# A change to a kernel

A Trainium2 kernel in Tile for eight cores. Each change is traced through the code before it is run; then its result is given, and at the end why.

## The inputs

From the reference program:

~~~python
D_MODEL = 1024
BATCH = 1
SEQ = 256
DEPTH = 1
D_MIX = D_MODEL
CONV_WIDTH = D_MIX // 2
CONV_GROUPS = 8
CONV_K = 3
GLA_WIDTH = D_MIX - CONV_WIDTH
GLA_HEADS = 4
GLA_DV = GLA_WIDTH // GLA_HEADS
GLA_DK = GLA_DV // 2
GLA_RANK = 16
GLA_NORMALIZER = 16.0
GLA_CHUNK = 64
N_EXPERTS = 32
TOP_K = 4
D_FF = D_MODEL
SWIGLU_LIMIT = 7.0
SWIGLU_ALPHA = 1.702
MOE_BLOCK = 256
RMS_EPS = 1e-5
D_IN = 3 * CONV_WIDTH + 2 * GLA_HEADS * GLA_DK + 2 * GLA_WIDTH + GLA_RANK
kernel_name = "hybrid_conv_gla_moe_block"
_drawn_inputs = setup_float32
def setup_float32(seed: int = 0) -> dict:
    key = jax.random.key(0)
    ks = jax.random.split(key, 17)
    f32 = jnp.float32
    def nrm(k, shape, scale):
        return jax.random.normal(k, shape, f32) * scale
    return {
        "x": nrm(ks[0], (BATCH, SEQ, D_MODEL), 1.0),
        "norm_mix_g": 1.0 + nrm(ks[1], (DEPTH, D_MODEL), 0.02),
        "w_in": nrm(ks[2], (DEPTH, D_MODEL, D_IN), D_MODEL ** -0.5),
        "conv_w": nrm(ks[3], (DEPTH, CONV_K, CONV_WIDTH), CONV_K ** -0.5),
        "w_gk_up": nrm(ks[4], (DEPTH, GLA_RANK, GLA_HEADS * GLA_DK), GLA_RANK ** -0.5),
        "b_gk_up": nrm(ks[5], (DEPTH, GLA_HEADS * GLA_DK), 0.1),
        "gla_norm_g": 1.0 + nrm(ks[6], (DEPTH, GLA_DV), 0.02),
        "w_out": nrm(ks[7], (DEPTH, D_MIX, D_MODEL), D_MIX ** -0.5),
        "norm_ffn_g": 1.0 + nrm(ks[8], (DEPTH, D_MODEL), 0.02),
        "w_router": nrm(ks[9], (DEPTH, D_MODEL, N_EXPERTS), D_MODEL ** -0.5),
        "b_router": nrm(ks[10], (DEPTH, N_EXPERTS), 0.01),
        "w_gate_up": nrm(ks[11], (DEPTH, N_EXPERTS, D_MODEL, 2 * D_FF), D_MODEL ** -0.5),
        "b_gate_up": nrm(ks[12], (DEPTH, N_EXPERTS, 2 * D_FF), 0.02),
        "w_down": nrm(ks[13], (DEPTH, N_EXPERTS, D_FF, D_MODEL), D_FF ** -0.5),
        "b_down": nrm(ks[14], (DEPTH, N_EXPERTS, D_MODEL), 0.02),
        "norm_final_g": 1.0 + nrm(ks[15], (D_MODEL,), 0.02),
    }
def setup_float32(seed=0):
    import zlib
    import numpy as np
    out = dict(_drawn_inputs(seed))
    spreads = {}
    factors = {'gla_norm_g': 3.248,
     'b_router': 2.917,
     'b_gate_up': 6.225,
     'b_down': 7.204,
     'norm_final_g': 2.868}
    for name, (base, spread) in spreads.items():
        noise = np.random.default_rng([zlib.crc32(name.encode()), seed]).standard_normal(out[name].shape)
        drawn = base * np.exp(spread * noise) if base else spread * noise
        out[name] = jnp.asarray(drawn.astype(out[name].dtype))
    for name, factor in factors.items():
        out[name] = (out[name] * factor).astype(out[name].dtype)
    return out
def setup_inputs():
    return {k: jnp.asarray(v).astype(jnp.bfloat16) for k, v in setup_float32(0).items()}
~~~

## The kernel

This version passes the check below. Lines that stand in the diff are not repeated here, as marked.

~~~python
# ... lines 1 to 5 stand in the diff
ALU = mybir.AluOpType
ACT = mybir.ActivationFunctionType
AX = mybir.AxisListType
EPS = 1e-5
GROUPS = [list(range(8))]
C = 64
def input_shard_spec():
    r8 = ("core_a", "core_b", "hbm")
    return {
        "conv_w": (None, None, r8),
        "w_gk_up": (None, None, ("core_a", "core_b")),
        "b_gk_up": (None, ("core_a", "core_b")),
        "gla_norm_g": (None, "hbm"),
        "w_gate_up": (None, r8, None, None),
        "b_gate_up": (None, r8, None),
        "w_down": (None, r8, None, None),
        "b_down": (None, r8, None),
    }
def kernel(tc, ins, outs):
# ... lines 25 to 30 stand in the diff
    x_d = ins["x"][0]
    out_d = outs[0][0]
    def dep(a, b):
# ... lines 34 to 70 stand in the diff
        xown = T("xown", [32, 1024], BF)
# ... lines 72 to 88 stand in the diff
            d = nc.sync.dma_start(out=out, in_=in_)
            if len(stream) >= 3:
                dep(d, stream[-3])
# ... lines 92 to 122 stand in the diff
        mc16 = T("mc16", [128, 128])
        G.tensor_scalar(mc16[:], mc[:], 1.0 / 16, None, ALU.mult)
        ms16 = T("ms16", [128, 128])
        G.affine_select(out=ms16[:], in_=ones_f[:], pattern=[[-1, 128]], compare_op=ALU.is_gt, fill=0.0, base=0, channel_multiplier=1)
# ... lines 127 to 133 stand in the diff
        io_s = T("io_s", [128, C])
        G.iota(io_s[:], pattern=[[1, C]], base=0, channel_multiplier=0, allow_small_or_imprecise_dtypes=True)
        ek_f = T("ek_f", [128, 16])
        V.tensor_reduce(ek_f[:], ident_f[:].rearrange("k (r m) -> k m r", r=8), axis=AX.X, op=ALU.add)
        ej = T("ej", [128, 2, 32], BF)
# ... lines 139 to 178 stand in the diff
                PE.matmul(p[0:m, :], wi[:, dt, c0:c0 + m], hT[:, dt, :], start=dt == 0, stop=dt == 7)
            return p
# ... lines 181 to 187 stand in the diff
        for j in range(2):
            PE.matmul(gg_ps[:, j, :], gkl[0:17, j * 128:(j + 1) * 128], wup[:], start=True, stop=True)
        la_a = T("la_a", [128, 2, 64])
        S.activation(la_a[:], gg_ps[:], ACT.Abs)
        la_m = T("la_m", [128, 2, 64])
        V.tensor_scalar(la_m[:], gg_ps[:], 0.0, None, ALU.min)
        S.activation(la_a[:], la_a[:], ACT.Exp, scale=-1.0)
        S.activation(la_a[:], la_a[:], ACT.Ln, bias=1.0)
        la = T("la", [128, 2, 128])
# ... lines 197 to 252 stand in the diff
            intra.append(PE.matmul(o_ps[:, j * 128:(j + 1) * 128], vt[:, j, :], sT[:, j, :], start=j == 0, stop=False, skip_group_check=True))
# ... lines 254 to 288 stand in the diff
                p = ps([128, 512])
# ... lines 290 to 296 stand in the diff
                cc.wait_inc(sem, inc, acquire=[dst])
            def ag(dst, src, sem):
# ... lines 299 to 305 stand in the diff
                cs = slice(h * 512, (h + 1) * 512)
                PE.matmul(p[:], ident[0:32, 0:32], xown[:, cs], start=True, stop=False)
                for j in range(2):
                    PE.matmul(p[:], ej[:, j, :], rx[:, j, cs], start=False, stop=j == 1)
                S.activation(junk[0:32, cs], p[:], ACT.Square, accum_out=ss2[:, h:h + 1])
                V.tensor_copy(x1[:, cs], p[:])
            r2 = T("r2", [32, 1])
            V.tensor_tensor(r2[:], ss2[:, 0:1], ss2[:, 1:2], ALU.add)
            V.tensor_scalar(r2[:], r2[:], 1.0 / 1024, EPS, ALU.mult, ALU.add)
            G.tensor_tensor(r2[:], r2[:], mhalf[:], ALU.pow)
            hx = T("hx", [32, 1056], BF)
            wrg = T("wrg", [128, 8, 32])
            for dt in range(8):
                G.tensor_scalar(wrg[:, dt, :], wr_b[:, dt, :], vecT[:, 8 + dt:9 + dt], None, ALU.mult)
            x1t_ps = ps([128, 8, 32])
            for dt in range(8):
                PE.transpose(x1t_ps[:, dt, :], x1[:, dt * 128:(dt + 1) * 128], ident_f[0:32, 0:32])
            x1t = T("x1t", [128, 8, 32])
            S.copy(x1t[:], x1t_ps[:])
            V.scalar_tensor_tensor(hx[:, 0:1024], x1[:], r2[:], gffb[:], ALU.mult, ALU.mult)
            lg_ps = ps([32, 32])
            for dt in range(8):
                PE.matmul(lg_ps[:], x1t[:, dt, :], wrg[:, dt, :], start=dt == 0, stop=dt == 7)
            lg = T("lg", [32, 32])
            V.scalar_tensor_tensor(lg[:], lg_ps[:], r2[:], brb[:], ALU.mult, ALU.add)
            mx, mi = T("mx", [32, 8]), T("mi", [32, 8], U32)
            V.max(mx[:], lg[:])
            V.max_index(mi[:], mx[:], lg[:])
            mif = T("mif", [32, 4])
            V.tensor_copy(mif[:], mi[:, 0:4])
            nm = T("nm", [32, 1])
            V.tensor_scalar(nm[:], mx[:, 0:1], -1.0, None, ALU.mult)
            ex, es = T("ex", [32, 4]), T("es", [32, 1])
            S.activation(ex[:], mx[:, 0:4], ACT.Exp, bias=nm[:], accum_out=es[:])
            V.reciprocal(es[:], es[:])
            V.tensor_scalar(ex[:], ex[:], es[:], None, ALU.mult)
            eq = T("eq", [32, 4, 32])
            V.tensor_tensor(eq[:], io_s[0:32, 0:32].unsqueeze(1).to_broadcast([32, 4, 32]), mif[:].unsqueeze(2).to_broadcast([32, 4, 32]), ALU.is_equal)
            V.tensor_tensor(eq[:], eq[:], ex[:].unsqueeze(2).to_broadcast([32, 4, 32]), ALU.mult)
            gsum = T("gsum", [32, 32])
            V.tensor_reduce(gsum[:], eq[:].rearrange("p k e -> p e k"), axis=AX.X, op=ALU.add)
            V.tensor_copy(hx[:, 1024:1056], gsum[:])
            ag(hall[:], hx[:], cc.sems[1])
            gf = T("gf", [128, 2, 4])
            V.tensor_copy(gf[:], hall[:, :, bass.ds(1024 + 4 * pid_v, 4)])
            mk = T("mk", [128, 2, 4], BF)
# ... lines 352 to 358 stand in the diff
            V.tensor_tensor(po[:], po[:], pos_ps[:], ALU.add)
            sel = T("sel", [128, 2, 4, C], BF)
            selg = T("selg", [128, 2, 4, C], BF)
            for j in range(2):
# ... lines 363 to 376 stand in the diff
                for j in range(2):
                    PE.transpose(p[:, st, j * 128:(j + 1) * 128], selg[:, j, 2 * st:2 * st + 2].rearrange("p e s -> p (e s)"), ident[:])
            V.tensor_copy(selT[:], p[:])
# ... lines 380 to 385 stand in the diff
                    PE.matmul(o, bgu[:, ft * 128:(ft + 1) * 128], ind[:, e, :], start=ft % 8 == 0, stop=False, skip_group_check=True)
# ... lines 387 to 393 stand in the diff
                V.tensor_scalar(um, up[:], 7.0, -7.0, ALU.min, ALU.max)
                V.scalar_tensor_tensor(um, um, 1.0, gm, ALU.add, ALU.mult)
# ... lines 396 to 402 stand in the diff
                do = wk.tile([128, 2, 256], BF, name="do")
                for st in range(2):
                    p = ps([128, 256])
                    for h in range(2):
                        e = 2 * st + h
# ... lines 408 to 414 stand in the diff
                    p = ps([128, 256])
                    for st in range(2):
                        PE.matmul(p[:], selT[:, st, j * 128:(j + 1) * 128], do[:, st, :], start=st == 0, stop=st == 1)
# ... lines 418 to 432 stand in the diff
~~~

## The check

Each version is built for the chip and then run in the instruction-level simulator with its race detector on. The run must end, and the outputs must be finite and agree with the reference within bounds. A version can fail by a data race, a semaphore race, a deadlock, NaN or inf, wrong values, a read of memory that it has not written, or a refusal by the build. The simulator fills memory that was never written with NaN and refuses most reads of bytes that still belong to an earlier tile. Tile gives a tile its slot at its first write; tiles of one tag take their slots in the order in which the code first writes them, while other ready work may be reordered; a deadlock over slots is found when the kernel is built.

## Change 1, to the kernel above

~~~diff
--- before.py
+++ after.py
@@ -1,5 +1,6 @@
 from concourse import mybir
 import concourse.bass as bass
+FH = mybir.dt.float16
 BF = mybir.dt.bfloat16
 F32 = mybir.dt.float32
 U32 = mybir.dt.uint32
@@ -25,6 +26,7 @@
     nc = tc.nc
     V, S, PE, G = nc.vector, nc.scalar, nc.tensor, nc.gpsimd
     pid = nc.sync.partition_id()
+    pid_a = nc.scalar.partition_id()
     pid_v = nc.vector.partition_id()
     head = pid // 2
     other = pid + 1 - 2 * (pid % 2)
@@ -34,37 +36,51 @@
         tc.add_manual_dep(a.ins, b.ins.name, mybir.DependencyInfo(mybir.DependencyClass.Sync, mybir.DependencyReason.DATA), reason="pace")
     def order(a, b):
         tc.add_manual_dep(a.ins, b.ins.name, mybir.DependencyInfo(mybir.DependencyClass.NoSync, mybir.DependencyReason.DATA), reason="order")
-    with tc.sbuf_pool(name="sb", bufs=1) as sb, tc.sbuf_pool(name="wgu", bufs=7) as wgup, \
+    with tc.sbuf_pool(name="sb", bufs=1) as sb, tc.sbuf_pool(name="wgu", bufs=28) as wgup, \
          tc.sbuf_pool(name="wk", bufs=2) as wk, tc.psum_pool(name="ps", bufs=8) as psp:
         def T(name, shape, dt=F32, tag=None):
             return sb.tile(shape, dt, name=name, tag=tag or name)
         def ps(shape, dt=F32):
             return psp.tile(shape, dt, name="ps", tag="ps")
+        S.preload_act_table_set("natural_log_exp_and_others")
+        ones_b = T("ones_b", [128, 512], BF)
+        V.memset(ones_b[:], 1.0)
+        ones_f = T("ones_f", [128, 128])
+        G.memset(ones_f[:], 1.0)
+        ident_f = T("ident_f", [128, 128])
+        G.affine_select(out=ident_f[:], in_=ones_f[:], pattern=[[-1, 128]], compare_op=ALU.is_equal, fill=0.0, base=0, channel_multiplier=1)
+        identh = T("identh", [128, 128], FH)
+        V.tensor_copy(identh[:], ident_f[:])
+        ident = T("ident", [128, 128], BF)
+        V.tensor_copy(ident[:], ident_f[:])
+        epst = T("epst", [128, 1])
+        V.memset(epst[:], EPS)
         x_sb = T("x_sb", [128, 2, 1024], BF, "s0")
-        for j in range(2):
-            nc.sync.dma_start(out=x_sb[:, j, :], in_=x_d[j * 128:(j + 1) * 128, :])
-        vec = T("vec", [32, 128], BF)
-        V.memset(vec[:], 0.0)
-        S.dma_start(out=vec[0:8, :], in_=ins["norm_mix_g"][0].rearrange("(a p) -> a p", p=128))
-        S.dma_start(out=vec[8:16, :], in_=ins["norm_ffn_g"][0].rearrange("(a p) -> a p", p=128))
-        S.dma_start(out=vec[16:19, 0:64], in_=ins["conv_w"][0])
-        S.dma_start(out=vec[19:20, 64:128], in_=ins["gla_norm_g"][:, :])
-        wup_b = T("wup_b", [17, 64], BF)
-        S.dma_start(out=wup_b[0:16, :], in_=ins["w_gk_up"][0])
-        S.dma_start(out=wup_b[16:17, :], in_=ins["b_gk_up"][:, :])
+        vecA = T("vecA", [8, 128], BF)
+        nc.sync.dma_start(out=x_sb[:, 0, :], in_=x_d[0:128, :])
+        S.dma_start(out=x_sb[:, 1, :], in_=x_d[128:256, :])
+        S.dma_start(out=vecA[:], in_=ins["norm_mix_g"][0].rearrange("(a p) -> a p", p=128))
         wi = T("wi", [128, 8, 528], BF, "s2")
         wv = ins["w_in"][0].rearrange("(a p) c -> p a c", p=128)
-        def ldw(dst, n, off):
-            return nc.sync.dma_start(out=wi[:, :, dst:dst + n], in_=wv[:, :, bass.ds(off, n)])
-        nc.sync.dma_start(out=wi[:, :, 512:528], in_=wv[:, :, 3072:3088])
-        ldw(192, 64, 1792 + 64 * head)
-        ldw(64, 64, 1536 + 64 * head)
-        ldw(256, 64, 2048 + 64 * other)
-        ldw(320, 64, 2048 + 64 * pid)
-        ldw(448, 64, 2560 + 64 * pid)
-        ldw(0, 64, 64 * pid)
-        ldw(384, 64, 1024 + 64 * pid)
-        ldw(128, 64, 512 + 64 * pid)
+        def ldw(eng, dst, n, off):
+            return eng.dma_start(out=wi[:, :, dst:dst + n], in_=wv[:, :, off if isinstance(off, slice) else bass.ds(off, n)])
+        ldw(S, 512, 16, slice(3072, 3088))
+        ldw(nc.sync, 192, 64, 1792 + 64 * head)
+        ldw(nc.sync, 256, 64, 2048 + 64 * other)
+        ldw(nc.sync, 320, 64, 2048 + 64 * pid)
+        ldw(S, 64, 64, 1536 + 64 * (pid_a // 2))
+        ldw(S, 0, 64, 64 * pid_a)
+        ldw(nc.sync, 128, 64, 512 + 64 * pid)
+        ldw(nc.sync, 384, 64, 1024 + 64 * pid)
+        ldw(nc.sync, 448, 64, 2560 + 64 * pid)
+        wup_b = T("wup_b", [17, 64], BF)
+        G.dma_start(out=wup_b[0:16, :], in_=ins["w_gk_up"][0])
+        G.dma_start(out=wup_b[16:17, :], in_=ins["b_gk_up"][:, :])
+        vecB = T("vecB", [32, 128], BF)
+        G.memset(vecB[:], 0.0)
+        G.dma_start(out=vecB[0:8, :], in_=ins["norm_ffn_g"][0].rearrange("(a p) -> a p", p=128))
+        G.dma_start(out=vecB[16:19, 0:64], in_=ins["conv_w"][0])
+        G.dma_start(out=vecB[19:20, 64:128], in_=ins["gla_norm_g"][:, :])
         wo = T("wo", [128, 1024], BF)
         nc.sync.dma_start(out=wo[0:64, :], in_=ins["w_out"][0][bass.ds(64 * pid, 64), :])
         nc.sync.dma_start(out=wo[64:128, :], in_=ins["w_out"][0][bass.ds(512 + 64 * pid, 64), :])
@@ -72,17 +88,17 @@
         nc.sync.dma_start(out=xown[0:16, :], in_=x_d[bass.ds(16 * pid, 16), :])
         nc.sync.dma_start(out=xown[16:32, :], in_=x_d[bass.ds(128 + 16 * pid, 16), :])
         wr_b = T("wr_b", [128, 8, 32], BF)
-        S.dma_start(out=wr_b[:], in_=ins["w_router"][0].rearrange("(a p) c -> p a c", p=128))
+        nc.sync.dma_start(out=wr_b[:], in_=ins["w_router"][0].rearrange("(a p) c -> p a c", p=128))
         brb = T("brb", [32, 32], BF)
-        S.dma_start(out=brb[:], in_=ins["b_router"][:, :].to_broadcast([32, 32]))
         gffb = T("gffb", [32, 1024], BF, "s4")
-        S.dma_start(out=gffb[:], in_=ins["norm_ffn_g"][:, :].to_broadcast([32, 1024]))
         bgu = T("bgu", [128, 2048], BF)
         G.memset(bgu[:], 0.0)
-        S.dma_start(out=bgu[0:4, :], in_=ins["b_gate_up"][0])
         bd = T("bd", [128, 1024], BF)
         G.memset(bd[:], 0.0)
-        S.dma_start(out=bd[0:4, :], in_=ins["b_down"][0])
+        G.dma_start(out=brb[:], in_=ins["b_router"][:, :].to_broadcast([32, 32]))
+        G.dma_start(out=gffb[:], in_=ins["norm_ffn_g"][:, :].to_broadcast([32, 1024]))
+        G.dma_start(out=bgu[0:4, :], in_=ins["b_gate_up"][0])
+        G.dma_start(out=bd[0:4, :], in_=ins["b_down"][0])
         wgu, wd = [], []
         stream = []
         def wload(out, in_):
@@ -92,31 +108,20 @@
             stream.append(d)
         for e in range(4):
             src = ins["w_gate_up"][0, e].rearrange("(a p) c -> p a c", p=128)
-            hv = []
-            for h in range(2):
-                t = wgup.tile([128, 4, 2048], BF, name="wt", tag="wt")
-                for dt in range(4):
-                    wload(t[:, dt, :], src[:, 4 * h + dt, :])
-                hv.append(t)
-            wgu.append(hv)
+            wgu.append([])
+            for dt in range(8):
+                t = wgup.tile([128, 2048], BF, name="wt", tag="wt")
+                wload(t[:], src[:, dt, :])
+                wgu[e].append(t)
         for c in range(4):
-            t = wgup.tile([128, 4, 8, 256], BF, name="wt", tag="wt")
+            wd.append([])
             for e in range(4):
                 src = ins["w_down"][0, e].rearrange("(a p) c -> p a c", p=128)
-                wload(t[:, e], src[:, :, c * 256:(c + 1) * 256])
-            wd.append(t)
-        ones_f = T("ones_f", [128, 128])
-        V.memset(ones_f[:], 1.0)
-        ones_b = T("ones_b", [128, 128], BF)
-        V.memset(ones_b[:], 1.0)
+                t = wgup.tile([128, 8, 256], BF, name="wt", tag="wt")
+                wload(t[:], src[:, :, c * 256:(c + 1) * 256])
+                wd[c].append(t)
         mhalf = T("mhalf", [32, 1])
         V.memset(mhalf[:], -0.5)
-        epst = T("epst", [128, 1])
-        V.memset(epst[:], EPS)
-        ident_f = T("ident_f", [128, 128])
-        G.affine_select(out=ident_f[:], in_=ones_f[:], pattern=[[-1, 128]], compare_op=ALU.is_equal, fill=0.0, base=0, channel_multiplier=1)
-        ident = T("ident", [128, 128], BF)
-        V.tensor_copy(ident[:], ident_f[:])
         mc = T("mc", [128, 128])
         G.affine_select(out=mc[:], in_=ones_f[:], pattern=[[1, 128]], compare_op=ALU.is_ge, fill=0.0, base=0, channel_multiplier=-1)
         G.memset(mc[0:64, 64:128], 0.0)
@@ -127,7 +132,7 @@
         G.memset(ms16[64:128, 0:64], 0.0)
         G.tensor_scalar(ms16[:], ms16[:], 1.0 / 16, None, ALU.mult)
         lp = T("lp", [128, 128], BF)
-        G.affine_select(out=lp[:], in_=ones_b[:], pattern=[[1, 128]], compare_op=ALU.is_gt, fill=0.0, base=0, channel_multiplier=-1)
+        G.affine_select(out=lp[:], in_=ones_b[:, 0:128], pattern=[[1, 128]], compare_op=ALU.is_gt, fill=0.0, base=0, channel_multiplier=-1)
         ind = T("ind", [128, 4, C], BF)
         G.memset(ind[:], 1.0)
         G.affine_select(out=ind[:], in_=ind[:], pattern=[[-1, 4], [0, C]], compare_op=ALU.is_equal, fill=0.0, base=0, channel_multiplier=1)
@@ -139,40 +144,50 @@
         G.memset(ej[:], 0.0)
         for j in range(2):
             V.tensor_copy(ej[:, j, 16 * j:16 * j + 16], ek_f[:])
+        def warm(n, after=None):
+            t = ps([128, 512])
+            for _ in range(n):
+                m = PE.matmul(t[:], ones_b[:, 0:128], ones_b[:], start=True, stop=True)
+                if after is not None:
+                    order(m, after)
+                after = m
+            return after
+        wm = warm(20)
         ss = T("ss", [128, 2])
         junk = T("junk", [128, 1024], BF)
         junk2 = T("junk2", [128, 1024], BF, "s3")
         S.activation(junk[:], x_sb[:, 0, :], ACT.Square, accum_out=ss[:, 0:1])
         V.scalar_tensor_tensor(junk2[:], x_sb[:, 1, :], 1.0, x_sb[:, 1, :], ALU.mult, ALU.mult, accum_out=ss[:, 1:2])
         rstd = T("rstd", [128, 2])
+        xn = T("xn", [128, 2, 1024], FH, "s1b")
         S.activation(rstd[:], ss[:], ACT.Ln, scale=1.0 / 1024, bias=epst[:])
         S.activation(rstd[:], rstd[:], ACT.Exp, scale=-0.5)
-        rb_ps = ps([128, 256])
-        diag = T("diag", [128, 2, 128])
-        for j in range(2):
-            V.tensor_scalar(diag[:, j, :], ident_f[:], rstd[:, j:j + 1], None, ALU.mult)
-            PE.matmul(rb_ps[:, j * 128:(j + 1) * 128], ones_f[:], diag[:, j, :], start=True, stop=True)
-        rb = T("rb", [128, 256])
-        S.copy(rb[:], rb_ps[:])
+        for j in range(2):
+            V.tensor_scalar(xn[:, j, :], x_sb[:, j, :], rstd[:, j:j + 1], None, ALU.mult)
+        va_ps = ps([128, 8], BF)
+        PE.transpose(va_ps[:], vecA[:], ident[0:8, 0:8])
+        gmix = T("gmix", [128, 8])
+        V.tensor_copy(gmix[:], va_ps[:])
+        hT = T("hT", [128, 8, 256], FH, "s1")
+        last = None
+        for q in range(4):
+            xt_ps = ps([128, 2, 256], FH)
+            for k in range(2):
+                dt = 2 * q + k
+                for j in range(2):
+                    last = PE.transpose(xt_ps[:, k, j * 128:(j + 1) * 128], xn[:, j, dt * 128:(dt + 1) * 128], identh[:])
+                if k == 0:
+                    V.tensor_scalar(hT[:, dt, :], xt_ps[:, k, :], gmix[:, dt:dt + 1], None, ALU.mult)
+                else:
+                    S.activation(hT[:, dt, :], xt_ps[:, k, :], ACT.Copy, scale=gmix[:, dt:dt + 1])
         vec_ps = ps([128, 32], BF)
-        PE.transpose(vec_ps[:], vec[:], ident[0:32, 0:32])
+        PE.transpose(vec_ps[:], vecB[:], ident[0:32, 0:32])
         vecT = T("vecT", [128, 32])
         V.tensor_copy(vecT[:], vec_ps[:])
         mxw = T("mxw", [128, 12, 256], F32, "mx")
         mxn = iter(range(12))
         def M():
             return mxw[:, next(mxn), :]
-        hT = T("hT", [128, 8, 256], BF, "s1")
-        for half in range(2):
-            xt_ps = ps([128, 4, 256], BF)
-            for q in range(4):
-                dt = half * 4 + q
-                for j in range(2):
-                    PE.transpose(xt_ps[:, q, j * 128:(j + 1) * 128], x_sb[:, j, dt * 128:(dt + 1) * 128], ident[:])
-                if half == 0:
-                    V.tensor_scalar(hT[:, dt, :], xt_ps[:, q, :], vecT[:, dt:dt + 1], None, ALU.mult)
-                else:
-                    S.activation(hT[:, dt, :], xt_ps[:, q, :], ACT.Copy, scale=vecT[:, dt:dt + 1])
         def proj(c0, m):
             p = ps([128, 256])
             for dt in range(8):
@@ -181,7 +196,7 @@
         gk_ps = proj(512, 16)
         gkl = T("gkl", [32, 256])
         V.memset(gkl[:], 1.0)
-        V.tensor_tensor(gkl[0:16, :], gk_ps[0:16, :], rb[0:16, :], ALU.mult)
+        V.tensor_copy(gkl[0:16, :], gk_ps[0:16, :])
         wup = T("wup", [17, 64])
         V.tensor_copy(wup[:], wup_b[:])
         gg_ps = ps([128, 2, 64])
@@ -197,56 +212,52 @@
         G.memset(la[:], 0.0)
         V.tensor_tensor(la[:, :, 64:128], la_m[:], la_a[:], ALU.subtract)
         kt = T("kt", [128, 2, 64])
-        vt = T("vt", [128, 2, 128], BF)
+        vt = T("vt", [128, 2, 128])
         for j in range(2):
             p = ps([128, 192])
             for dt in range(8):
                 PE.matmul(p[:], hT[:, dt, j * 128:(j + 1) * 128], wi[:, dt, 192:384], start=dt == 0, stop=dt == 7)
-            S.activation(kt[:, j, :], p[:, 0:64], ACT.Copy, scale=rstd[:, j:j + 1])
-            S.activation(vt[:, j, :], p[:, 64:192], ACT.Copy, scale=rstd[:, j:j + 1])
-        e1, e2, e3 = M(), M(), M()
-        for c0, e in ((0, e1), (128, e2), (384, e3)):
-            p = proj(c0, 128)
-            V.tensor_tensor(e, p[:], rb[:], ALU.mult)
+            S.copy(kt[:, j, :], p[:, 0:64])
+            V.tensor_copy(vt[:, j, :], p[:, 64:192])
         bT_ps = ps([128, 256])
         br_ps = ps([128, 2, 64])
         for j in range(2):
             PE.matmul(bT_ps[:, j * 128:(j + 1) * 128], la[:, j, :], mc16[:], start=True, stop=True)
             PE.matmul(br_ps[:, j, :], ms16[:], la[:, j, 64:128], start=True, stop=True)
         eb, enb, er = M(), M(), T("er", [128, 2, 64])
+        S.activation(er[:], br_ps[:], ACT.Exp)
         S.activation(eb, bT_ps[:], ACT.Exp)
         S.activation(enb, bT_ps[:], ACT.Exp, scale=-1.0)
-        S.activation(er[:], br_ps[:], ACT.Exp)
-        qd, kd = T("qd", [128, 256], BF), T("kd", [128, 256], BF)
-        G.memset(qd[:], 0.0)
-        G.memset(kd[:], 0.0)
-        V.scalar_tensor_tensor(qd[64:128, :], e1[64:128, :], 0.125, eb[64:128, :], ALU.mult, ALU.mult)
-        V.tensor_tensor(kd[64:128, :], e2[64:128, :], enb[64:128, :], ALU.mult)
-        kx = T("kx", [128, 2, 2, 128], BF)
+        kx = T("kx", [128, 2, 2, 128])
         G.memset(kx[:], 0.0)
         for c in range(2):
             r = slice(64 * c, 64 * c + 64)
-            V.tensor_tensor(kx[r, :, c, 64:128], kt[r], er[r], ALU.mult)
-        sT = T("sT", [128, 2, 128], BF)
+            G.tensor_tensor(kx[r, :, c, 64:128], kt[r], er[r], ALU.mult)
+        p1 = proj(0, 128)
+        p2 = proj(128, 128)
+        hi, lo = slice(64, 128), slice(0, 64)
+        qd, kd = T("qd", [128, 256]), T("kd", [128, 256])
+        G.memset(qd[:], 0.0)
+        G.memset(kd[:], 0.0)
+        V.scalar_tensor_tensor(qd[hi, :], p1[hi, :], 0.125, eb[hi, :], ALU.mult, ALU.mult)
+        V.tensor_tensor(kd[hi, :], p2[hi, :], enb[hi, :], ALU.mult)
+        kv_ps = [ps([128, 128]) for _ in range(3)]
+        for n in range(3):
+            PE.matmul(kv_ps[n][:], kx[:, n // 2, n % 2, :], vt[:, n // 2, :], start=True, stop=True)
+        sT = T("sT", [128, 2, 128])
         for j in range(2):
             p = ps([128, 128])
             cs = slice(j * 128, (j + 1) * 128)
             PE.matmul(p[:], kd[:, cs], qd[:, cs], start=True, stop=True)
             V.tensor_tensor(sT[:, j, :], p[:], mc[:], ALU.mult)
-        st_f = None
-        st_b = []
+        st = []
         for n in range(3):
-            p = ps([128, 128])
-            PE.matmul(p[:], kx[:, n // 2, n % 2, :], vt[:, n // 2, :], start=True, stop=True)
             f = T(f"st_f{n}", [128, 128])
             if n == 0:
-                V.tensor_copy(f[:], p[:])
+                S.copy(f[:], kv_ps[n][:])
             else:
-                V.scalar_tensor_tensor(f[:], st_f[:], eb[:, 64 * n + 63:64 * n + 64], p[:], ALU.mult, ALU.add)
-            b = T(f"st_b{n}", [128, 128], BF)
-            G.tensor_copy(b[:], f[:])
-            st_f = f
-            st_b.append(b)
+                V.scalar_tensor_tensor(f[:], st[-1][:], eb[:, 64 * n + 63:64 * n + 64], kv_ps[n][:], ALU.mult, ALU.add)
+            st.append(f)
         o_ps = ps([128, 256])
         intra = []
         for j in range(2):
@@ -254,35 +265,36 @@
         order(intra[1], intra[0])
         for n in range(1, 4):
             cs = slice(64 * n, 64 * n + 64)
-            order(PE.matmul(o_ps[:, cs], st_b[n - 1][:], qd[:, cs], start=False, stop=True, skip_group_check=True), intra[n // 2])
+            order(PE.matmul(o_ps[:, cs], st[n - 1][:], qd[:, cs], start=False, stop=True, skip_group_check=True), intra[n // 2])
         o2 = T("o2", [128, 256], BF)
         S.activation(o2[:], o_ps[:], ACT.Square)
         so_ps = ps([128, 256])
-        PE.matmul(so_ps[:], ones_b[:], o2[:], start=True, stop=True)
+        PE.matmul(so_ps[:], ones_b[:, 0:128], o2[:], start=True, stop=True)
         ro = M()
-        S.activation(ro, so_ps[:], ACT.Ln, scale=1.0 / 128, bias=epst[:])
-        S.activation(ro, ro, ACT.Exp, scale=-0.5)
-        hi = slice(64, 128)
+        S.activation(ro[hi], so_ps[hi, :], ACT.Ln, scale=1.0 / 128, bias=epst[hi])
+        S.activation(ro[hi], ro[hi], ACT.Exp, scale=-0.5)
+        p3 = proj(384, 128)
         gs, gd = M(), M()
-        S.activation(gd[hi], e3[hi], ACT.Exp, scale=-1.0)
-        V.tensor_scalar(gd[hi], gd[hi], 1.0, None, ALU.add)
-        V.reciprocal(gd[hi], gd[hi])
-        V.scalar_tensor_tensor(gs[hi], e3[hi], vecT[hi, 19:20], gd[hi], ALU.mult, ALU.mult)
-        yT = T("yT", [128, 256], BF)
-        V.tensor_tensor(gs[hi], gs[hi], ro[hi], ALU.mult)
-        V.tensor_tensor(yT[hi], o_ps[hi], gs[hi], ALU.mult)
-        lo = slice(0, 64)
-        uc, cv = T("uc", [64, 258]), M()[0:64, :]
+        V.tensor_scalar(gd[hi], p3[hi, :], -1.0, 80.0, ALU.mult, ALU.min)
+        S.activation(gd[hi], gd[hi], ACT.Exp)
+        S.activation(gd[hi], gd[hi], ACT.Ln, bias=1.0)
+        S.activation(gd[hi], gd[hi], ACT.Exp, scale=-1.0)
+        V.scalar_tensor_tensor(gs[hi], p3[hi, :], vecT[hi, 19:20], gd[hi], ALU.mult, ALU.mult)
+        yT = T("yT", [128, 256], FH)
+        V.tensor_tensor(gs[hi], gs[hi], o_ps[hi, :], ALU.mult)
+        V.tensor_tensor(yT[hi], gs[hi], ro[hi], ALU.mult)
+        uc, cv, ug = T("uc", [64, 258]), M()[0:64, :], M()[0:64, :]
         G.memset(uc[:, 0:2], 0.0)
-        G.tensor_tensor(uc[:, 2:258], e1[lo], e3[lo], ALU.mult)
+        S.copy(ug, p1[lo, :])
+        V.tensor_tensor(uc[:, 2:258], ug, p3[lo, :], ALU.mult)
         G.tensor_scalar(cv, uc[:, 0:256], vecT[lo, 16:17], None, ALU.mult)
         V.scalar_tensor_tensor(cv, uc[:, 1:257], vecT[lo, 17:18], cv, ALU.mult, ALU.add)
         V.scalar_tensor_tensor(cv, uc[:, 2:258], vecT[lo, 18:19], cv, ALU.mult, ALU.add)
-        V.tensor_tensor(yT[lo], cv, e2[lo], ALU.mult)
-        px = T("px", [128, 2, 1024], BF, "s0")
-        rx = T("rx", [128, 2, 1024], BF)
+        V.tensor_tensor(yT[lo], cv, p2[lo, :], ALU.mult)
+        px = T("px", [128, 2, 1024], FH, "s0")
+        rx = T("rx", [128, 2, 1024], FH)
         hall = T("hall", [128, 2, 1056], BF)
-        oall = T("oall", [128, 2, 1024], BF)
+        oall = T("oall", [128, 2, 1026], BF)
         ry = [T(f"ry{c}", [128, 2, 256], BF) for c in range(4)]
         for j in range(2):
             for h in range(2):
@@ -290,7 +302,7 @@
                 cs = slice(h * 512, (h + 1) * 512)
                 PE.matmul(p[:], yT[:, j * 128:(j + 1) * 128], wo[:, cs], start=True, stop=True)
                 (V.tensor_copy if h else S.copy)(px[:, j, cs], p[:])
-        cc_cm = tc.collective(replica_groups=GROUPS, shared_outs=[rx[:], hall[:], oall[:]] + [r[:] for r in ry], sems=7)
+        cc_cm = tc.collective(replica_groups=GROUPS, shared_outs=[rx[:], hall[:], oall[:]] + [r[:] for r in ry], sems=10)
         with cc_cm as cc:
             def a2a(dst, src, sem):
                 inc = cc.remote_dma_broadcast_einops(dst, src, remote_sem=sem, rearrange="R (S p) j f -> S (R p) j f")
@@ -299,7 +311,7 @@
                 inc = cc.remote_dma_broadcast_einops(dst, src, remote_sem=sem, repeat="R (j p) f -> S (R p) j f", sizes={"j": 2})
                 cc.wait_inc(sem, inc, acquire=[dst])
             a2a(rx[:], px[:], cc.sems[0])
-            x1 = T("x1", [32, 1024])
+            x1 = T("x1", [32, 1024], F32, "s1b")
             ss2 = T("ss2", [32, 2])
             for h in range(2):
                 p = ps([32, 512])
@@ -352,7 +364,7 @@
             V.tensor_scalar(mk[:], gf[:], 0.0, None, ALU.is_gt)
             pos_ps = ps([128, 2, 4])
             PE.matmul(pos_ps[:, 0, :], lp[:], mk[:, 0, :], start=True, stop=True)
-            PE.matmul(pos_ps[:, 1, :], ones_b[:], mk[:, 0, :], start=True, stop=False)
+            PE.matmul(pos_ps[:, 1, :], ones_b[:, 0:128], mk[:, 0, :], start=True, stop=False)
             PE.matmul(pos_ps[:, 1, :], lp[:], mk[:, 1, :], start=False, stop=True)
             po = T("po", [128, 2, 4])
             V.tensor_scalar(po[:], mk[:], -1000.0, 1000.0, ALU.mult, ALU.add)
@@ -363,14 +375,7 @@
                 V.tensor_tensor(sel[:, j], po[:, j].unsqueeze(2).to_broadcast([128, 4, C]), io_s[:].unsqueeze(1).to_broadcast([128, 4, C]), ALU.is_equal)
             for j in range(2):
                 G.tensor_tensor(selg[:, j], sel[:, j], gf[:, j].unsqueeze(2).to_broadcast([128, 4, C]), ALU.mult)
-            xg = T("xg", [128, 8, 256], BF, "s0")
-            for q in range(4):
-                p = ps([128, 2, 256])
-                for k in range(2):
-                    dt = 2 * q + k
-                    for j in range(2):
-                        PE.matmul(p[:, k, :], hall[:, j, dt * 128:(dt + 1) * 128], sel[:, j].rearrange("p e s -> p (e s)"), start=j == 0, stop=j == 1)
-                (V.tensor_copy if q % 2 else S.copy)(xg[:, 2 * q:2 * q + 2, :], p[:])
+            xg = T("xg", [128, 4, 8, C], BF, "s0")
             selT = T("selT", [128, 2, 256], BF)
             p = ps([128, 2, 256], BF)
             for st in range(2):
@@ -380,6 +385,11 @@
             mow = T("mow", [128, 2, 3, 8, C], F32, "mx")
             acts = T("acts", [128, 4, 8, C], BF, "s2")
             for e in range(4):
+                p = ps([128, 8, C])
+                for dt in range(8):
+                    for j in range(2):
+                        PE.matmul(p[:, dt, :], hall[:, j, dt * 128:(dt + 1) * 128], sel[:, j, e, :], start=j == 0, stop=j == 1)
+                (V.tensor_copy if e % 2 else S.copy)(xg[:, e], p[:])
                 gp, up = ps([128, 8, C]), ps([128, 8, C])
                 for ft in range(16):
                     o = (gp if ft < 8 else up)[:, ft % 8, :]
@@ -387,7 +397,7 @@
                 for dt in range(8):
                     for ft in range(16):
                         o = (gp if ft < 8 else up)[:, ft % 8, :]
-                        PE.matmul(o, wgu[e][dt // 4][:, dt % 4, ft * 128:(ft + 1) * 128], xg[:, dt, e * C:(e + 1) * C], start=False, stop=dt == 7, skip_group_check=True)
+                        PE.matmul(o, wgu[e][dt][:, ft * 128:(ft + 1) * 128], xg[:, e, dt, :], start=False, stop=dt == 7, skip_group_check=True)
                 gm, sg, um = (mow[:, e % 2, i] for i in range(3))
                 V.tensor_scalar(gm, gp[:], 7.0, None, ALU.min)
                 S.activation(sg, gm, ACT.Sigmoid, scale=1.702)
@@ -396,7 +406,8 @@
                 V.tensor_tensor(acts[:, e], um, sg, ALU.mult)
             gfin = T("gfin", [32, 1024], BF, "s4")
             G.dma_start(out=gfin[:], in_=ins["norm_final_g"][:].unsqueeze(0).to_broadcast([32, 1024]))
-            x2 = T("x2", [32, 1024], F32, "s1")
+            r3 = T("r3", [32, 1])
+            res = T("res", [128, 2, 1024], BF, "s1")
             ss3 = T("ss3", [32, 4])
             for c in range(4):
                 cs = slice(c * 256, (c + 1) * 256)
@@ -408,7 +419,7 @@
                         o = p[64 * h:64 * h + 64, :]
                         PE.matmul(o, ind[:, e, :], bd[:, cs], start=True, stop=False, skip_group_check=True)
                         for ft in range(8):
-                            PE.matmul(o, acts[:, e, ft, :], wd[c][:, e, ft, :], start=False, stop=ft == 7, skip_group_check=True)
+                            PE.matmul(o, acts[:, e, ft, :], wd[c][e][:, ft, :], start=False, stop=ft == 7, skip_group_check=True)
                     (V.tensor_copy if st else S.copy)(do[:, st, :], p[:])
                 py = wk.tile([128, 2, 256], BF, name="py")
                 for j in range(2):
@@ -418,15 +429,21 @@
                     (V.tensor_copy if j else S.copy)(py[:, j, :], p[:])
                 a2a(ry[c][:], py[:], cc.sems[2 + c])
                 p = ps([32, 256])
+                PE.matmul(p[:], ident_f[0:32, 0:32], x1[:, cs], start=True, stop=False)
                 for j in range(2):
-                    PE.matmul(p[:], ej[:, j, :], ry[c][:, j, :], start=j == 0, stop=j == 1)
-                V.tensor_tensor(x2[:, cs], p[:], x1[:, cs], ALU.add)
-                S.activation(junk[0:32, cs], x2[:, cs], ACT.Square, accum_out=ss3[:, c:c + 1])
-            r3 = T("r3", [32, 1])
-            V.tensor_reduce(r3[:], ss3[:], axis=AX.X, op=ALU.add)
-            V.tensor_scalar(r3[:], r3[:], 1.0 / 1024, EPS, ALU.mult, ALU.add)
-            G.tensor_tensor(r3[:], r3[:], mhalf[:], ALU.pow)
-            of = T("of", [32, 1024], BF, "s3")
-            V.scalar_tensor_tensor(of[:], x2[:], r3[:], gfin[:], ALU.mult, ALU.mult)
-            ag(oall[:], of[:], cc.sems[6])
-        nc.sync.dma_start(out=out_d.rearrange("(j q) d -> q j d", q=128), in_=oall[:])
+                    PE.matmul(p[:], ej[:, j, :], ry[c][:, j, :], start=False, stop=j == 1)
+                S.activation(junk[0:32, cs], p[:], ACT.Square, accum_out=ss3[:, c:c + 1])
+                of = wk.tile([32, 258], BF, name="of")
+                V.tensor_tensor(of[:, 0:256], p[:], gfin[:, cs], ALU.mult)
+                w = 256
+                if c == 2:
+                    V.tensor_reduce(r3[:], ss3[:, 0:3], axis=AX.X, op=ALU.add)
+                    V.tensor_scalar(r3[:], r3[:], 1.0 / 1024, EPS, ALU.mult, ALU.add)
+                if c == 3:
+                    V.scalar_tensor_tensor(r3[:], ss3[:, 3:4], 1.0 / 1024, r3[:], ALU.mult, ALU.add)
+                    G.tensor_tensor(of[:, 256:258].bitcast(F32), r3[:], mhalf[:], ALU.pow)
+                    w = 258
+                ag(oall[:, :, c * 256:c * 256 + w], of[:, 0:w], cc.sems[6 + c])
+        for j in range(2):
+            V.tensor_scalar(res[:, j, :], oall[:, j, 0:1024], oall[:, j, 1024:1026].bitcast(F32), None, ALU.mult)
+            nc.sync.dma_start(out=out_d[j * 128:(j + 1) * 128, :], in_=res[:, j, :])
~~~

### Trace

1. Inventory of the diff.
 - Header: name `FH` for float16; `pid_a` on the scalar engine.
 - Setup: `wgu` pool 7 → 28 buffers; constants move up, plus `identh` and an act-table preload; `vec` splits into `vecA` and `vecB`; DMAs are spread over sync, scalar and gpsimd.
 - Weights: one `wt` tile per 4 KiB piece.
 - `warm` matmuls; `xn` (tag `s1b`), `gmix`, an fp16 `hT`; `rb` and `diag` go.
 - GLA: fp32 `vt/kx/qd/kd/sT/st`; `p1`, `p2`, `p3` are read from PSUM.
 - fp16 `yT/px/rx`; `oall` 1024 → 1026 columns; 7 → 10 semaphores.
 - `xg` is built per expert in one bank `[128, 8, C]`.
 - Tail: residual through PE, four gathers of `of`, fp32 statistic in two bf16 columns, `res` on tag `s1`.

2. Weight pool. Old: 7 tiles of 4*2048*2 = 16384 bytes = 114688. New: 28 of 4096 = 114688. Written tiles: 32 for gate/up, then 16 for down. Tile 28 (e=3, dt=4) takes a slot when an early expert-0 tile is released by `wgu[e][dt][:, ft * 128:...]`. Can the blocked sync queue stop expert 0? Its inputs are loaded earlier, and what follows in code on sync is the remaining weight loads and then the output stores. No cycle among the printed lines.

3. Input DMAs. `wi` columns: 512:528, 192, 256, 320, 64, 0, 128, 384 and 448, each 64 wide, the same nine pieces with the same source offsets as before. `1536 + 64 * (pid_a // 2)` equals the old `64 * head` form. No column of `wi` is left unwritten.

4. The split of `vec`. Old rows: 0:8 `norm_mix_g`, 8:16 `norm_ffn_g`, 16:19 conv, 19 the GLA gain. New `vecA[:]` holds `norm_mix_g`, and `gmix[:, dt:dt + 1]` scales `hT` from it: correct. New `vecB` is zeroed by `G.memset(vecB[:], 0.0)`, then `G.dma_start(out=vecB[0:8, :], in_=ins["norm_ffn_g"]...)`, then 16:19 and 19:20. No printed line writes rows 8:16. After the transpose, `vecT` has the FFN gain in columns 0..7 and zeros in 8..15.

5. Who reads `vecT`? Conv reads 16, 17, 18 and the GLA gain reads 19: unmoved. The remaining printed reader is `G.tensor_scalar(wrg[:, dt, :], wr_b[:, dt, :], vecT[:, 8 + dt:9 + dt], None, ALU.mult)`. Is that line in a hunk? The hunk at old line 299 ends at `p = ps([32, 512])`, after the `ss2` allocation and the loop header, and the next begins at old line 352. The line lies between them, so it stays. Trips: dt=0 reads column 8, dt=4 column 12, dt=7 column 15. All are zero, so `wrg` is zero in all eight trips.

6. Following the zero. `lg_ps` sums `x1t` times zero, giving 0. `lg = lg_ps * r2 + brb` leaves just `b_router`, the same row for every token. `V.max_index` thus picks the same four experts for all 256 tokens with the same gates. The reference routes by the normalized token. Moreover, each chosen expert receives 256 tokens where `io_s` covers C = 64 slots, so positions from 64 up match no slot in `sel` and drop out. Everything stays finite: the softmax over four bias values is ordinary, and unmatched selections are zero. Most tokens lose their expert output, which is of the order of the residual. That is no rounding difference.

7. Could anything fail earlier? PSUM slots: at `p3` the long-lived tiles are `p1`, `p2`, `o_ps` and at most `so_ps`; with `p3` that is five of eight banks. `bT_ps` and `br_ps` are freed by exps that need no later bank, and the `kv_ps` banks are freed by the `f` writes. No slot cycle with a free pool.

8. Legality. Transposes write fp16 from fp16 into `xt_ps` and bf16 into `va_ps`, in the input's dtype, as the Trainium skill's PSUM page requires. GpSimd operands `kt`, `er`, `kx`, `uc`, `cv`, `r3` are SBUF. Does a VectorE instruction take two PSUM tensors? `gs[hi] * o_ps`, `p3 * vecT * gd` and `ug * p3[lo]` each take one; `ug` is copied out for that purpose. The PE takes fp16 with bf16 in `hT`×`wi`, `yT`×`wo` and `ej`×`rx`; the skill does not state a rule on that mix.

9. Accumulation. In `p[:, dt, :]` eight groups share one bank, each with `start=j == 0`. A `first_mm` clears bits for the whole bank, not data, per the same page. In code order each group's j=1 precedes the next group's j=0, so finished sums survive. The residual matmul starts its bank and the two `ej` matmuls add to the same bytes.

10. Tail. `of[:, 256:258].bitcast(F32)` starts at byte 512. `oall` rows are 2052 bytes per j, so the statistic sits at 2048 and at 2052 + 2048 = 4100, both multiples of 4. Column slices 0:256, 256:512, 512:768 and 768:1026 cover all 1026. Semaphores: 0, 1, 2..5, 6..9, ten in all, one per transfer. `r3` at c=2 sums three chunks with EPS, and c=3 adds the fourth. Is the low half of the fp32 a possible NaN pattern read as bf16? It is carried by a copy and read back as F32, and the `res` multiply reads columns 0:1024 as bf16, so no arithmetic takes it as bf16.

11. Shared tags. `xn` and `x1` on `s1b` are 4096 bytes each; `hT` and `res` on `s1` likewise. `M()` is called seven times against twelve slices. None collides.

12. Forecast. Steps 4 to 6 give a fault certain on every schedule: the FFN gain moved to `vecB[0:8]` while `wrg` still reads columns 8 to 15, which the memset left at zero. The zeros are written memory, so neither NaN nor an unwritten read arises. The kernel should build and finish with finite outputs, then miss the reference because routing ignores the tokens.

Verdict before the run: it gives wrong values (chance of passing: 3 in 100).

### Result

The version was refused by the build.

~~~text
ValueError: Not enough space for pool "wk" with 5.0625 kb per partition, max_allocated=0 in MemoryType.SB. There was 2.8125 kb per partition left
Pool allocated at kernel.py:48
~~~

## Trying a fix

The message sizes pool "wk": two buffers of "do" and "py" at 1024 bytes and of "of" at 516, padded to 544, make 5184 bytes, or 5.0625 kb. Only 2880 bytes, or 2.8125 kb, remained, so 2304 are missing. The new "of" adds 1088; fp32 `kx`, `qd`, `kd`, `vt`, `sT` and the wider `ones_b` add more in "sb". Lost sharing helped set it off: the old `of` reused `junk2`'s tag "s3", which now has one user. A repair must free 2304 bytes without touching the fp32 tiles. `junk2`, `kx` and `hx` live one after another and have nearly equal sizes; sharing "s3" returns 4096 bytes. Step 4's misplaced `norm_ffn_g` rows are a second fault, so they move to 8:16, where `wrg` reads.

~~~diff
--- before.py
+++ after.py
@@ -79,5 +79,5 @@
         vecB = T("vecB", [32, 128], BF)
         G.memset(vecB[:], 0.0)
-        G.dma_start(out=vecB[0:8, :], in_=ins["norm_ffn_g"][0].rearrange("(a p) -> a p", p=128))
+        G.dma_start(out=vecB[8:16, :], in_=ins["norm_ffn_g"][0].rearrange("(a p) -> a p", p=128))
         G.dma_start(out=vecB[16:19, 0:64], in_=ins["conv_w"][0])
         G.dma_start(out=vecB[19:20, 64:128], in_=ins["gla_norm_g"][:, :])
@@ -229,5 +229,5 @@
         S.activation(eb, bT_ps[:], ACT.Exp)
         S.activation(enb, bT_ps[:], ACT.Exp, scale=-1.0)
-        kx = T("kx", [128, 2, 2, 128])
+        kx = T("kx", [128, 2, 2, 128], F32, "s3")
         G.memset(kx[:], 0.0)
         for c in range(2):
@@ -326,5 +326,5 @@
             V.tensor_scalar(r2[:], r2[:], 1.0 / 1024, EPS, ALU.mult, ALU.add)
             G.tensor_tensor(r2[:], r2[:], mhalf[:], ALU.pow)
-            hx = T("hx", [32, 1056], BF)
+            hx = T("hx", [32, 1056], BF, "s3")
             wrg = T("wrg", [128, 8, 32])
             for dt in range(8):
~~~

Tag "s3" grows to 2112 bytes while 2048 and 2112 vanish, leaving 6976 for the 5184 of "wk". First writes keep code order, and `kx` waits only for `junk2`, `hx` only for the `kv_ps` matmuls, so no slot cycle appears. Routing regains its gain in columns 8 to 15. What remains is risk the refusal hid: fp16 beside bf16 operands, the split gathers of `oall`, and a slot or accumulation order never yet simulated. Chance of passing: 80 in 100.

The patched version produced NaN or inf.

~~~text
concourse.bass_interp.WorkerFailure: Worker process crashed during simulation: 4 (exit code 1)
Worker 4 raised bass_rust.NonfiniteError: of_1547 has 1 nan elements, 0.012112403100775194%
~~~

### A second try, on top of the first

The pool message is gone, so the space repair held; a second fault it hid now shows. Worker 4 refuses one NaN element in `of_1547`. Its percentage, 0.0121124, is one part in 8256, and 32 * 258 is 8256: the full "of" tile counted as bf16. Columns 0:256 hold ordinary products; columns 256:258 hold the two halves of an fp32 written through `.bitcast(F32)`. The high half is a sane exponent, but the low half is arbitrary mantissa bits and, likely here, has all eight bf16 exponent bits set. Step 10 dismissed that pattern because it is only copied; reading the tile as bf16 is already refused. The wire can carry real bf16 numbers instead: the rounded statistic and its remainder, added in fp32 after the gather, which keeps `ag` and its 258 columns.

~~~diff
--- before.py
+++ after.py
@@ -442,8 +442,12 @@
                 if c == 3:
                     V.scalar_tensor_tensor(r3[:], ss3[:, 3:4], 1.0 / 1024, r3[:], ALU.mult, ALU.add)
-                    G.tensor_tensor(of[:, 256:258].bitcast(F32), r3[:], mhalf[:], ALU.pow)
+                    G.tensor_tensor(r3[:], r3[:], mhalf[:], ALU.pow)
+                    V.tensor_copy(of[:, 256:257], r3[:])
+                    V.tensor_tensor(of[:, 257:258], r3[:], of[:, 256:257], ALU.subtract)
                     w = 258
                 ag(oall[:, :, c * 256:c * 256 + w], of[:, 0:w], cc.sems[6 + c])
-        for j in range(2):
-            V.tensor_scalar(res[:, j, :], oall[:, j, 0:1024], oall[:, j, 1024:1026].bitcast(F32), None, ALU.mult)
+        rs = T("rs", [128, 2, 1])
+        V.tensor_tensor(rs[:], oall[:, :, 1024:1025], oall[:, :, 1025:1026], ALU.add)
+        for j in range(2):
+            V.tensor_scalar(res[:, j, :], oall[:, j, 0:1024], rs[:, j, :], None, ALU.mult)
             nc.sync.dma_start(out=out_d[j * 128:(j + 1) * 128, :], in_=res[:, j, :])
~~~

Both transmitted columns are now finite bf16 values whatever the mantissa, so neither "of" nor `oall` can show a NaN pattern there. The remainder is rounded to bf16, leaving a relative error near 2**-17, far below the rounding of `res`. The tile "rs" takes a few bytes of 1792 free. Worker 4 reached the last chunk, so most of the kernel has run; what remains untested includes the final comparison and any race reported at the end. Chance of passing: 88 in 100.

The patched version passed the check.

The run confirms the two tries together: pools fit, no non-finite value is reported, and outputs agree; the patched version was not run on a chip. The first try cures the refusal by the build and mends the gain rows. The second try only quiets the simulator's check: a gather from bf16 to bf16 is not a cast, and the first try read the two halves back as one fp32, so no arithmetic there took the pattern as a bf16 number. Given up: the exact fp32 statistic, now two bf16 terms, and some overlap, since `kx` waits for `junk2`'s slot and `hx` for `kx`'s.

## Why change 1 failed

The rule comes from the message: a pool is refused when its buffers exceed what the pools before it leave. Before the change nothing but a small margin protected these lines. "sb" grew by 1600 net, so the old version had 2880 + 1600 − 4096 = 384 bytes spare.

The second refusal, in the run of the first try, has its own rule: the simulator refused "of", a bf16 tile, for one element that counts as NaN. The message names the tile and its count but no instruction. That the element is the low half of the fp32, and that the refused access is the gather's read of it as bf16, is inferred from the printed code and the count; the pass after only those two columns and their readers changed agrees with it. In the version before the change, `of` and `oall` held only bf16 numbers.

On a chip. The build refuses this version, so no program exists and nothing reaches a chip.

The trace in hindsight. The place no step visited is the SBUF total. Step 2 added up only `wgu`, and step 11, "None collides", compared sizes on shared tags. Both left unchecked whether "sb" and "wk" still fit, so step 12, "The kernel should build", fell, and with it the verdict of wrong values.

Step 10 saw the low half of the fp32 as a possible NaN pattern and let it pass because "no arithmetic takes it as bf16". The run of the first try refused the tile: `ag` is handed `of[:, 0:w]` as bf16, so the absence of arithmetic did not satisfy the simulator. Whether the pattern appears depends on the mantissa, and one worker was named with one element.

Steps 4 to 6 found a further slip in the code: `vecB[0:8, :]` is written while `wrg` reads `vecT[:, 8 + dt:9 + dt]`. The patched version writes `vecB[8:16, :]`. The wrong values forecast from it were not run, since the build stops first and both tries carried the mend.

To carry over. When a change widens tiles from bf16 to fp32 and adds a tile to a double-buffered pool in a nearly full SBUF, add up every tag in bytes, per pool and times its buffers, before tracing values. When it packs an fp32 into bf16 columns, ask of every access, moves included, which dtype it reads.
